# Reordering of the mixer's norm tail and first query units: last gate chunk's tap sum on VectorE, a second std buffer, filler matmuls, interleaved query passes

A Trainium2 kernel in raw Bass, reviewed for correctness before it was run.

## The reference

~~~python
import jax, jax.numpy as jnp
from jax import lax
import numpy as np
D_MODEL = 1024
BATCH = 1
SEQ = 512
DEPTH = 1
DEC_BATCH = 1
DEC_SEQ = 32
PAST_LEN = 512
CHUNK = 64
MIX_WIDTH = D_MODEL
WIDTH_A = MIX_WIDTH // 2
WIDTH_B = MIX_WIDTH - WIDTH_A
IN_COLS = 3 * WIDTH_A + 2 * WIDTH_B
CONV_A = 3
CONV_B = 31
N_KEYS = 128
N_EXPERTS = N_KEYS * N_KEYS
PEER_HEADS = 8
PEER_TOPK = 16
D_KEY = 128
PEER_BLOCK = 128
EPS = 1e-6
kernel_name = 'hymba_style_conv_hybrid_peer_stream_step'
def rmsnorm(x, g):
    xf = x.astype(jnp.float32)
    y = xf * lax.rsqrt(jnp.mean(xf * xf, axis=-1, keepdims=True) + EPS)
    return (y * g.astype(jnp.float32)).astype(x.dtype)
def layernorm(x, g, b):
    xf = x.astype(jnp.float32)
    mu = jnp.mean(xf, axis=-1, keepdims=True)
    xc = xf - mu
    y = xc * lax.rsqrt(jnp.mean(xc * xc, axis=-1, keepdims=True) + EPS)
    return (y * g.astype(jnp.float32) + b.astype(jnp.float32)).astype(x.dtype)
def causal_dwconv(hist, x, w):
    k = w.shape[0]
    xp = jnp.concatenate([hist.astype(x.dtype), x], axis=1)
    y = lax.conv_general_dilated(xp, w[:, None, :].astype(x.dtype), window_strides=(1,), padding='VALID',
                                 dimension_numbers=('NWC', 'WIO', 'NWC'), feature_group_count=x.shape[-1])
    return y, xp[:, -(k - 1):]
def token_mixers(xn, hist_a, hist_b, w_in, conv_a_w, conv_b_w, conv_b_b, conv_norm_g, conv_norm_b,
                 out_norm_a_g, out_norm_b_g, w_out):
    proj = jnp.einsum('bld,de->ble', xn, w_in)
    h_a, c_a, b_a, v_b, g_b = jnp.split(
        proj, [WIDTH_A, 2 * WIDTH_A, 3 * WIDTH_A, 3 * WIDTH_A + WIDTH_B], axis=-1)
    conv_out_a, new_a = causal_dwconv(hist_a, c_a * h_a, conv_a_w)
    y_a = rmsnorm(b_a * conv_out_a, out_norm_a_g)
    glu = v_b * jax.nn.sigmoid(g_b)
    conv_out_b, new_b = causal_dwconv(hist_b, glu, conv_b_w)
    z = jax.nn.silu(layernorm(conv_out_b + conv_b_b.astype(glu.dtype), conv_norm_g, conv_norm_b))
    y_b = rmsnorm(z, out_norm_b_g)
    y = jnp.einsum('ble,ed->bld', jnp.concatenate([y_a, y_b], axis=-1), w_out)
    return y, new_a, new_b
def peer_tokens(xt, w_q, sub_keys, u_experts, v_experts):
    q = jnp.einsum('td,de->te', xt, w_q).reshape(xt.shape[0], PEER_HEADS, 2, D_KEY)
    s = jnp.einsum('thpc,hpkc->thpk', q, sub_keys).astype(jnp.float32)
    s1, i1 = lax.top_k(s[:, :, 0], PEER_TOPK)
    s2, i2 = lax.top_k(s[:, :, 1], PEER_TOPK)
    cand = (s1[..., :, None] + s2[..., None, :]).reshape(xt.shape[0], PEER_HEADS, PEER_TOPK * PEER_TOPK)
    top_s, j = lax.top_k(cand, PEER_TOPK)
    e = (jnp.take_along_axis(i1, j // PEER_TOPK, axis=-1) * N_KEYS
         + jnp.take_along_axis(i2, j % PEER_TOPK, axis=-1))
    gate = jax.nn.softmax(top_s, axis=-1).astype(xt.dtype)
    u = jnp.take(u_experts, e, axis=0)
    v = jnp.take(v_experts, e, axis=0)
    act = jax.nn.gelu(jnp.einsum('td,thkd->thk', xt, u), approximate=False)
    return jnp.einsum('thk,thkd->td', gate * act, v)
def peer(xn, w_q, sub_keys, u_experts, v_experts):
    n, l, d = xn.shape
    t = n * l
    xt = xn.reshape(t, d)
    fn = lambda blk: peer_tokens(blk, w_q, sub_keys, u_experts, v_experts)
    if t % PEER_BLOCK == 0 and t > PEER_BLOCK:
        out = lax.map(fn, xt.reshape(t // PEER_BLOCK, PEER_BLOCK, d)).reshape(t, d)
    else:
        out = fn(xt)
    return out.reshape(n, l, d)
def trunk(x, hist_a, hist_b, norm_mix_g, w_in, conv_a_w, conv_b_w, conv_b_b, conv_norm_g, conv_norm_b,
          out_norm_a_g, out_norm_b_g, w_out, norm_ffn_g, w_q, sub_keys, u_experts, v_experts, final_norm_g):
    new_a, new_b = [], []
    for layer in range(DEPTH):
        y, ha, hb = token_mixers(rmsnorm(x, norm_mix_g[layer]), hist_a[layer], hist_b[layer], w_in[layer],
                                 conv_a_w[layer], conv_b_w[layer], conv_b_b[layer], conv_norm_g[layer],
                                 conv_norm_b[layer], out_norm_a_g[layer], out_norm_b_g[layer], w_out[layer])
        h = x + y
        x = h + peer(rmsnorm(h, norm_ffn_g[layer]), w_q[layer], sub_keys[layer], u_experts[layer], v_experts[layer])
        new_a.append(ha)
        new_b.append(hb)
    return rmsnorm(x, final_norm_g), jnp.stack(new_a), jnp.stack(new_b)
def setup_inputs(seed: int = 0) -> dict:
    key = jax.random.key(seed)
    ks = jax.random.split(key, 20)
    f32 = jnp.float32
    def nrm(k, shape, scale):
        return jax.random.normal(k, shape, f32) * scale
    def gain(k, shape):
        return 1.0 + 0.05 * jax.random.normal(k, shape, f32)
    return {
        'x_prompt': nrm(ks[0], (BATCH, SEQ, D_MODEL), 1.0),
        'x_sample': nrm(ks[1], (DEC_BATCH, DEC_SEQ, D_MODEL), 1.0),
        'cache_conv_a': nrm(ks[2], (DEPTH, DEC_BATCH, CONV_A - 1, WIDTH_A), 1.0),
        'cache_conv_b': nrm(ks[3], (DEPTH, DEC_BATCH, CONV_B - 1, WIDTH_B), 1.0),
        'norm_mix_g': gain(ks[4], (DEPTH, D_MODEL)),
        'w_in': nrm(ks[5], (DEPTH, D_MODEL, IN_COLS), D_MODEL ** -0.5),
        'conv_a_w': nrm(ks[6], (DEPTH, CONV_A, WIDTH_A), CONV_A ** -0.5),
        'conv_b_w': nrm(ks[7], (DEPTH, CONV_B, WIDTH_B), CONV_B ** -0.5),
        'conv_b_b': nrm(ks[8], (DEPTH, WIDTH_B), 0.02),
        'conv_norm_g': gain(ks[9], (DEPTH, WIDTH_B)),
        'conv_norm_b': nrm(ks[10], (DEPTH, WIDTH_B), 0.02),
        'out_norm_a_g': gain(ks[11], (DEPTH, WIDTH_A)),
        'out_norm_b_g': gain(ks[12], (DEPTH, WIDTH_B)),
        'w_out': nrm(ks[13], (DEPTH, MIX_WIDTH, D_MODEL), MIX_WIDTH ** -0.5),
        'norm_ffn_g': gain(ks[14], (DEPTH, D_MODEL)),
        'w_q': nrm(ks[15], (DEPTH, D_MODEL, PEER_HEADS * 2 * D_KEY), D_MODEL ** -0.5),
        'sub_keys': nrm(ks[16], (DEPTH, PEER_HEADS, 2, N_KEYS, D_KEY), D_KEY ** -0.5),
        'u_experts': nrm(ks[17], (DEPTH, N_EXPERTS, D_MODEL), D_MODEL ** -0.5),
        'v_experts': nrm(ks[18], (DEPTH, N_EXPERTS, D_MODEL), PEER_HEADS ** -0.5),
        'final_norm_g': gain(ks[19], (D_MODEL,)),
    }
def reference(x_prompt, x_sample, cache_conv_a, cache_conv_b, norm_mix_g, w_in, conv_a_w, conv_b_w, conv_b_b,
              conv_norm_g, conv_norm_b, out_norm_a_g, out_norm_b_g, w_out, norm_ffn_g, w_q, sub_keys,
              u_experts, v_experts, final_norm_g):
    zeros_a = jnp.zeros((DEPTH, x_prompt.shape[0], CONV_A - 1, WIDTH_A), x_prompt.dtype)
    zeros_b = jnp.zeros((DEPTH, x_prompt.shape[0], CONV_B - 1, WIDTH_B), x_prompt.dtype)
    y_prompt, conv_a_prompt, conv_b_prompt = trunk(
        x_prompt, zeros_a, zeros_b, norm_mix_g, w_in, conv_a_w, conv_b_w, conv_b_b, conv_norm_g, conv_norm_b,
        out_norm_a_g, out_norm_b_g, w_out, norm_ffn_g, w_q, sub_keys, u_experts, v_experts, final_norm_g)
    y_sample, conv_a_sample, conv_b_sample = trunk(
        x_sample, cache_conv_a, cache_conv_b, norm_mix_g, w_in, conv_a_w, conv_b_w, conv_b_b, conv_norm_g,
        conv_norm_b, out_norm_a_g, out_norm_b_g, w_out, norm_ffn_g, w_q, sub_keys, u_experts, v_experts,
        final_norm_g)
    return (y_prompt, y_sample, conv_a_prompt, conv_b_prompt, conv_a_sample, conv_b_sample)
_drawn_inputs = setup_inputs
def setup_inputs(seed=0):
    import zlib
    import numpy as np
    out = dict(_drawn_inputs(seed))
    spreads = {}
    factors = {'conv_norm_b': 3.316}
    for name, (base, spread) in spreads.items():
        noise = np.random.default_rng([zlib.crc32(name.encode()), seed]).standard_normal(out[name].shape)
        drawn = base * np.exp(spread * noise) if base else spread * noise
        out[name] = __import__('jax').numpy.asarray(drawn.astype(out[name].dtype))
    for name, factor in factors.items():
        out[name] = (out[name] * factor).astype(out[name].dtype)
    return out
~~~

## The kernel before

This version passed the check below.

Parts that the change does not touch are left out, as marked.

~~~python
from contextlib import ExitStack
import concourse.bass as bass
from concourse import mybir
F32 = mybir.dt.float32
F32R = mybir.dt.float32r
U32 = mybir.dt.uint32
I32 = mybir.dt.int32
F16 = mybir.dt.float16
ALU = mybir.AluOpType
ACT = mybir.ActivationFunctionType
AX_X = mybir.AxisListType.X
P = 128
D = 1024
KC = D // P
T_PROMPT, T_SAMPLE = 512, 32
T = T_PROMPT + T_SAMPLE
HALF = T // 2
WIDTH = 512
WC = WIDTH // P
TAPS_A, TAPS_B = 3, 31
HIST_A, HIST_B = TAPS_A - 1, TAPS_B - 1
PAD_A = 2 * HIST_A + T
PAD_B = 2 * HIST_B + T
HEADS, TOPK, NKEYS = 8, 16, 128
TILES = T // P
EPS = 1e-6
HALF_D = D // 2
SQ_X = KC
SQ_H = SQ_X + 3 * WC
SQ_Y = SQ_H + KC + 2
Y_PIECES = 4
XQ = KC
RING = 4
N_IN, N_OUT, N_Q = 5 * WC, KC, 2 * HEADS
N_U = NKEYS
N_V = NKEYS
GROUP = 16
GROUPS = N_V // GROUP
QUARTER = 4
QUARTERS = GROUP // QUARTER
GATE_PIECES = 3
OUTPUTS = 2 * KC
FIRST_OUT = N_IN
FIRST_Q = FIRST_OUT + N_OUT
FIRST_U = FIRST_Q + N_Q
FIRST_V = FIRST_U + N_U
N_UNITS = FIRST_V + N_V
GATE_UP = 2.0 ** 14
GATHERED = 160
DENSE = T - GATHERED
TILE_AT = tuple(t * P for t in range(TILES))
DTILES = TILES - 1
PACKED = GATHERED - P
PACKED_AT = T - PACKED
PARTS = P // PACKED
PACKED_HEADS = HEADS // PARTS
GT = 32
GTS = DENSE // GT
BATCH = 4
BATCHES = GT // BATCH
U_BEFORE = 17
U_AFTER = N_U // RING - U_BEFORE - GTS
LOW_LAP = FIRST_V // RING
WHOLE = HEADS * TOPK
SLOTS = WHOLE + PACKED_HEADS * TOPK
GATE_ROWS = TILES * HEADS + PACKED_HEADS
ROWS_RING = 8
EARLY_HEADS = 2
DOTS_FIRST = (0,) + 7 * (2,)
DOTS_DENSE = (0, 8) + 6 * (11,)
DOTS_PACKED = 8
DOTS_A_GROUP = 5
DOTS_EARLY = sum(DOTS_FIRST) + sum(DOTS_DENSE) + DOTS_PACKED
DOTS_BEFORE = DOTS_EARLY + GTS * DOTS_A_GROUP
FIRST_SUM, LAST_SUM = 3, N_V - 8
AHEAD = 3
MADE_AHEAD = AHEAD + 1
WARM_UP = 12
def value_slot(m):
    return (m + WHOLE) % SLOTS
def sums_until(v):
    return SLOTS * (min(max(v + 1, FIRST_SUM), LAST_SUM) - FIRST_SUM) // (LAST_SUM - FIRST_SUM)
FIRST_FETCH = FIRST_Q + 7
DOTS_AT = ((0, 0), (6, 0), (9, 4), (14, 14), (24, 22), (72, 88), (78, DOTS_EARLY),
# ... lines 85 to 94 left out
PARAMS = {}
N_PARAMS = 0
# ... lines 97 to 101 left out
CACHE_A = WC * 2 * HIST_A
N_CACHE = CACHE_A + WC * 2 * HIST_B
def build(nc, stream, x_t, params, sub_keys, u_rows, v_rows, final_g, y_dense, y_rows, caches):
    gates_dram = nc.dram_tensor("gates_dram", (GTS, P, NKEYS, GT), F32, kind="Internal").ap()
    acts_dram = nc.dram_tensor("acts_dram", (N_U // QUARTER, P, QUARTER * DENSE), F32, kind="Internal").ap()
    with ExitStack() as ctx:
        def sb_in(stack, name, shape, dt=F32):
            return stack.enter_context(nc.sbuf_tensor(name, shape, dt))
        def sb(name, shape, dt=F32):
            return sb_in(ctx, name, shape, dt)
        def sem(name):
            return ctx.enter_context(nc.semaphore(name))
# ... lines 114 to 211 left out
        ps_unit = ctx.enter_context(nc.psum_tensor("ps_unit", [P, 4, 512], F32))
        ps_misc = ctx.enter_context(nc.psum_tensor("ps_misc", [P, 4, 512], F32))
# ... lines 214 to 228 left out
        late_out_done = sem("late_out_done")
        hid_made = sem("hid_made")
        sum_done = sem("sum_done")
        std_made = sem("std_made")
        sq_added = sem("sq_added")
        a_added = sem("a_added")
        silu_added = sem("silu_added")
        rstd_made = sem("rstd_made")
        nrm_made = sem("nrm_made")
        mov_hi_made = sem("mov_hi_made")
        mov_lo_made = sem("mov_lo_made")
        low_odd_made = sem("low_odd_made")
        in_scaled = sem("in_scaled")
# ... lines 242 to 299 left out
        def halves(ap):
            return ap.rearrange("p (a b) -> p a b", a=2)
        def half(ap, a):
            return ap[:, a * HALF:(a + 1) * HALF]
        def dense_psum(j):
# ... lines 305 to 316 left out
        def wait_split(engine, lap, j, by_dve):
            if by_dve:
                engine.wait_ge(low_made, RING * (lap - LOW_LAP) + j + 1)
            else:
                engine.wait_ge(hi_made, RING * lap + j + 1)
                engine.wait_ge(lo_made, RING * lap + j + 1)
        def unit_psum(j):
            return ps_unit[:, 2 * (j % 2):2 * (j % 2) + 2, 0:HALF]
        def sum_psum(pair_of_banks):
            return ps_misc[:, 2 * pair_of_banks:2 * pair_of_banks + 2, 0:HALF]
        def tap_product(c, k):
            at = (k + TAPS_A * (c % 2)) * PAD_A
            return nrm[:].rearrange("p k t -> p (k t)")[:, at:at + HIST_A + T]
        tap_sums = [ps_misc[:, 2 * n:2 * n + 2, :].rearrange("p b n -> p (b n)")[:, 0:HIST_B + T] for n in range(2)]
        def out_psum(q):
            return sum_psum(q - 2) if q in (2, 3) else unit_psum(q)
        @block.sync
        def _(sp):
            def load(lap, j, by_dve=False):
                if not (isinstance(lap, int) and lap == 0):
                    wait_split(sp, lap - 1, j, by_dve)
                src = stream[bass.ds(RING * lap + j, 1)].rearrange("a p n -> p (a n)")
                sp.dma_start(raw[:, j, :], src).then_inc(raw_in[j], 16)
            def load_acts(quarter, s):
                for n in range(2):
# ... lines 342 to 410 left out
        def _(pool):
# ... lines 412 to 426 left out
            def step(ins):
                ins.then_inc(pool_step, 1)
                steps[0] += 1
                pool.wait_ge(pool_step, steps[0])
            def times(out, a, b):
                return nc.gpsimd.tensor_tensor(out, a, b, ALU.mult)
            def plus(out, a, b):
                return nc.gpsimd.tensor_tensor(out, a, b, ALU.add)
            rstd_2 = std[:]
            pool.wait_ge(lo_made, 1)
            split_low(0, 1)
            for u in range(N_IN):
                if u == 0:
                    split_low(0, 2)
                    split_low(0, 3)
                    pool.wait_ge(rstd_made, 1)
                elif 1 < u < N_IN - 1:
                    split_low((u + 2) // RING, (u + 2) % RING)
                if u == 2:
                    step(times(rstd_2, rstd[:], rstd[:]))
                c, part = (u - 2 * WC) // 3, (u - 2 * WC) % 3
                pool.wait_ge(act_took, u + 1)
                if u == 0:
                    continue
                if u < 2 * WC:
                    times(proj[:, u], proj[:, u], rstd[:]).then_inc(in_scaled, 1)
                    continue
                h, cc, b = (proj[:, 2 * WC + 3 * c + n] for n in range(3))
                if part == 1:
                    step(times(h, h, rstd_2))
                    pool.wait_ge(pads_ready, 1)
                    times(pad_a[:, c, HIST_A:HIST_A + T_PROMPT], h[:, 0:T_PROMPT], cc[:, 0:T_PROMPT])
                    times(pad_a[:, c, 2 * HIST_A + T_PROMPT:PAD_A], h[:, T_PROMPT:T],
                          cc[:, T_PROMPT:T]).then_inc(pad_a_made, 1)
                if part == 2:
                    times(b, b, rstd[:]).then_inc(pool_step, 1)
                    pool.wait_ge(taps_made, c + 1)
                    taps = [tap_product(c, k) for k in range(TAPS_A)]
                    plus(taps[0], taps[0], taps[1]).then_inc(pool_step, 1)
                    steps[0] += 2
                    pool.wait_ge(pool_step, steps[0])
                    plus(h[:, 0:T_PROMPT], taps[0][:, 0:T_PROMPT], taps[2][:, 0:T_PROMPT])
                    step(plus(h[:, T_PROMPT:T], taps[0][:, HIST_A + T_PROMPT:], taps[2][:, HIST_A + T_PROMPT:]))
                    times(h, h, b).then_inc(ya_made, 1)
            def fetch(n):
                table, s = (u_rows, n) if n < SLOTS else (v_rows, value_slot(n - SLOTS))
                if n == 0:
                    pool.wait_ge(rows_turned, 2)
                if n <= WHOLE and n % TOPK == 0:
                    pool.wait_ge(expert_made, n // TOPK + 1)
                if n >= ROWS_RING:
                    pool.wait_ge(row_used, n - ROWS_RING + 1)
                nc.gpsimd.indirect_dma_start(
                    out=rows[:, n % ROWS_RING, :], out_offset=None, in_=table,
# ... lines 481 to 483 left out
            for u in range(N_IN + 1, FIRST_U):
# ... lines 485 to 487 left out
                if u == FIRST_Q + 2:
                    for a in range(2):
                        if a == 1:
                            split_low(u // RING, u % RING)
                        for k in range(1, KC, 2):
                            pool.wait_ge(mov_hi_made, (2 + a) * KC + k + 1)
                            pool.wait_ge(nrm_made, a * KC + k + 1)
                            nc.gpsimd.tensor_tensor(half(mov_lo[:, k], a), half(nrm[:, k], a),
# ... lines 496 to 499 left out
                if u == FIRST_OUT + RING:
                    for c in range(1, WC):
                        pool.wait_ge(sq_made, SQ_X + 2 * WC + c + 1)
                        ins = plus(sq[:, 0], sq[:, 0], sq[:, c])
                        if c < WC - 1:
# ... lines 505 to 514 left out
        def _(pe):
            def unit(lap, j, hi, lo):
                u = RING * lap + j
                pe.wait_ge(hi_made, u + 1)
                pe.wait_ge(lo_made, u + 1)
                out = unit_psum(j)
                for k in range(KC):
                    for n, (w, m) in enumerate(((w_hi, hi), (w_hi, lo), (w_lo, hi))):
                        for a in range(2):
                            last = nc.tensor.matmul(out[:, a, :], w[:, j, k * P:(k + 1) * P],
                                                    m[:, k, a * HALF:(a + 1) * HALF],
                                                    start=(k == 0 and n == 0), stop=(k == KC - 1 and n == 2))
                last.then_inc(unit_done, 1)
            def channel_sum(src, ks, chunks, to, n_sq=None):
                for k in ks:
                    if n_sq is not None:
                        pe.wait_ge(sq_made, n_sq + k + 1)
                    for a in range(2):
                        last = nc.tensor.matmul(sum_psum(to)[:, a, :], ones[:], src(k)[:, a * HALF:(a + 1) * HALF],
                                                start=(k == 0), stop=(k == chunks - 1))
                    if k == chunks - 1:
                        last.then_inc(sum_done, 1)
            def total(squares, n, last_made, to, halves_of=(0, 1)):
                for src, last_one in ((squares[:, 0], False), (squares[:, KC - 1], True)):
                    if last_one:
# ... lines 540 to 546 left out
            def first_units():
                def passes(j, w, m, k, first=False, last=False):
                    for a in range(2):
                        ins = nc.tensor.matmul(unit_psum(j)[:, a, :], w[:, j, k * P:(k + 1) * P], half(m[:, k], a),
                                               start=first, stop=last)
                    return ins
                pe.wait_ge(hi_made, 1)
                for k in range(KC):
                    pe.wait_ge(mov_hi_made, k + 1)
                    passes(0, w_hi, mov_hi, k, first=(k == 0))
                    if k > 0:
# ... lines 558 to 588 left out
            with pe.Fori(1, N_IN // RING) as lap:
                for j in range(RING):
                    pe.wait_ge(act_took, RING * lap + j - 1)
                    unit(lap, j, mov_hi, mov_lo)
            def out_unit(group, n):
                j = n % RING
                ready = KC + group * WC if n == 0 else None
                u = FIRST_OUT + group * WC + n
                pe.wait_ge(hi_made, u + 1)
                pe.wait_ge(lo_made, u + 1)
                for o in range(2):
                    q = KC * group + 2 * n + o
                    if q in (2, 3):
                        pe.wait_ge(std_made, 5 - q)
                    elif q > 3:
                        pe.wait_ge(dve_took, q - 3 if q < 6 else q - 1)
                    out = out_psum(q)
                    for k in range(WC):
                        if ready and o == 0:
                            pe.wait_ge(mov_hi_made, ready + k + 1)
                            pe.wait_ge(mov_lo_made, ready + k + 1)
                        for m, (w, mov) in enumerate(((w_hi, mov_hi), (w_hi, mov_lo), (w_lo, mov_hi))):
                            for a in range(2):
                                at = (WC * o + k) * P
                                last = nc.tensor.matmul(out[:, a, :], w[:, j, at:at + P],
                                                        mov[:, WC * group + k, a * HALF:(a + 1) * HALF],
                                                        start=(k == 0 and m == 0), stop=(k == WC - 1 and m == 2))
                    last.then_inc(unit_done if o else out_half_done, 1)
            pe.wait_ge(conv_b_made, WC)
            channel_sum(lambda c: proj[:, 2 * c], range(WC), WC, 0)
            channel_sum(lambda c: sq[:, c], range(WC), WC, 1, SQ_X + WC - 1)
            pe.wait_ge(a_added, 1)
            pe.wait_ge(sq_made, SQ_X + 2 * WC)
            channel_sum(lambda n: sq[:, (WC, KC - 1)[n]], range(2), 2, 0)
            pe.wait_ge(act_took, N_IN)
            out_unit(0, 0)
            out_unit(0, 1)
# ... lines 626 to 630 left out
            for n in range(WC - 1):
                out_unit(1, n)
            pe.wait_ge(hi_made, FIRST_Q)
            pe.wait_ge(lo_made, FIRST_Q)
            for a in range(2):
                for o in range(2):
                    if a == 0:
                        pe.wait_ge(dve_took, OUTPUTS - 3 + o)
                    for k in range(WC):
                        for m, (w, mov) in enumerate(((w_hi, mov_hi), (w_hi, mov_lo), (w_lo, mov_hi))):
                            at = (WC * o + k) * P
                            last = nc.tensor.matmul(unit_psum(o)[:, a, :], w[:, RING - 1, at:at + P],
                                                    half(mov[:, WC + k], a),
                                                    start=(k == 0 and m == 0), stop=(k == WC - 1 and m == 2))
                    last.then_inc(unit_done if a and o else late_out_done, 1)
            total(sq, 2, (sq_made, SQ_H + KC), 0, (0,))
            total(sq, 3, (sq_made, SQ_H + KC + 2), 0, (1,))
            pe.wait_ge(dve_took, OUTPUTS)
            def first_queries():
                for a in range(2):
                    for j in range(2):
                        if a == 0:
                            pe.wait_ge(hi_made, FIRST_Q + j + 1)
                            pe.wait_ge(lo_made, FIRST_Q + j + 1)
                        for k in range(KC):
                            if j == 0:
                                pe.wait_ge(mov_hi_made, (2 + a) * KC + k + 1)
                                if k % 2:
                                    pe.wait_ge(low_odd_made, (a * KC + k) // 2 + 1)
                                else:
                                    pe.wait_ge(mov_lo_made, 2 * KC + (a * KC + k) // 2 + 1)
                            for m, (w, mov) in enumerate(((w_hi, mov_hi), (w_hi, mov_lo), (w_lo, mov_hi))):
                                last = nc.tensor.matmul(unit_psum(j)[:, a, :], w[:, j, k * P:(k + 1) * P],
                                                        half(mov[:, k], a),
                                                        start=(k == 0 and m == 0), stop=(k == KC - 1 and m == 2))
                        if a == 1:
                            last.then_inc(unit_done, 1)
            def head_scores(head, s):
                pe.wait_ge(act_took, N_IN + 2 * head + 2)
                if not (isinstance(head, int) and head == 0):
                    pe.wait_ge(scores_took, head)
                for side in range(2):
                    for t, at in enumerate(TILE_AT):
                        nc.tensor.matmul(ps_misc[:, t // 2, (t % 2) * 256 + side * P:(t % 2) * 256 + side * P + P],
                                         q_ring[:, 2 * s + side, at:at + P], keys[:, 2 * head + side, :],
                                         start=True, stop=True)
                    part, at = (head % PARTS) * PACKED, (head // PARTS) * 2 * NKEYS + side * NKEYS
                    last = nc.tensor.matmul(ps_misc[part:part + PACKED, 2, at:at + NKEYS],
                                            q_ring[:, 2 * s + side, PACKED_AT:T], keys[:, 2 * head + side, :],
                                            start=True, stop=True)
                last.then_inc(scores_done, 1)
            first_queries()
            pe.wait_ge(ident_made, 2)
            pe.wait_ge(nrm_made, 2 * KC)
            for bank in (0, 2):
                for k in range(KC):
                    if bank == 2:
                        pe.wait_ge(packed_copied, 1)
# ... lines 689 to 691 left out
            def q_unit(n):
                u = FIRST_Q + n
                pe.wait_ge(hi_made, u + 1)
                pe.wait_ge(lo_made, u + 1)
                for a in range(2):
                    if n == 2:
                        pe.wait_ge(act_took, N_IN + 1)
                    elif a == 0:
                        pe.wait_ge(q_half_took, n - 2)
                    else:
                        pe.wait_ge(act_took, N_IN + n)
                    for k in range(KC):
                        for m, (w, mov) in enumerate(((w_hi, mov_hi), (w_hi, mov_lo), (w_lo, mov_hi))):
                            last = nc.tensor.matmul(ps_unit[:, a, 0:HALF], w[:, u % RING, k * P:(k + 1) * P],
                                                    half(mov[:, k], a), start=(k == 0 and m == 0),
                                                    stop=(k == KC - 1 and m == 2))
                    last.then_inc(unit_done if a else q_half_done, 1)
            for n in range(2, RING):
                q_unit(n)
# ... lines 711 to 787 left out
            def value_unit(lap, j, opening=False):
# ... lines 789 to 799 left out
                for t in range(DTILES):
                    for h in range(2):
                        last = value_half(j, t, h, prod_hi, w_lo)
                last.then_inc(unit_done, 1)
            pe.wait_ge(rows_in_made, 4)
            for j in range(RING):
# ... lines 806 to 809 left out
            for t, halves_done in ((0, (0, 1)), (1, (0, 1)), (2, (0,)), (2, (1,))):
                for j in range(RING):
                    if t == 0:
                        wait_split(pe, N_UNITS // RING - 1, j, True)
                        pe.wait_ge(prod_lo_made, N_V - RING + j + 1)
                    for m, w in ((prod_hi, w_hi), (prod_lo, w_hi), (prod_hi, w_lo)):
# ... lines 816 to 819 left out
        def _(act):
            def split_high(lap, j):
                lap, j = lap + j // RING, j % RING
                act.wait_ge(raw_in[j], 16 * (lap + 1))
                if not (isinstance(lap, int) and lap == 0):
                    act.wait_ge(unit_done, RING * (lap - 1) + j + 1)
                nc.scalar.activation(w_hi[:, j, :], raw[:, j, :], ACT.Copy).then_inc(hi_made, 1)
            def take(lap, j, out, func=ACT.Copy):
                act.wait_ge(unit_done, RING * lap + j + 1)
                nc.scalar.activation(halves(out), unit_psum(j % RING), func).then_inc(act_took, 1)
            def root(n, to, scale):
                act.wait_ge(sum_done, n)
                nc.scalar.activation(halves(std[:]), sum_psum(to), ACT.Sqrt, bias=eps[:], scale=scale).then_inc(std_made, 1)
            act.dma_start(par[:], params).then_inc(params_in, 16)
            act.wait_ge(consts_made, 2)
            nc.scalar.activation(first_copy[:], eps[:], ACT.Sqrt)
            act.wait_ge(params_in, 16)
            for k in range(KC):
                if k == 1:
                    split_high(0, 0)
                act.wait_ge(x_in[k * XQ // KC], 16)
                nc.scalar.activation(mov_hi[:, k], hid[:, k], ACT.Copy,
                                     scale=par_col("mix_g", k)).then_inc(mov_hi_made, 1)
            nc.scalar.activation(sum_psum(1), halves(hid[:, 0]), ACT.Square).then_inc(sq_made, 1)
            split_high(0, 1)
            for k in range(1, KC):
# ... lines 846 to 850 left out
            def gates_of(c):
                act.wait_ge(in_scaled, 2 * c + 1)
                nc.scalar.activation(proj[:, 2 * c + 1], proj[:, 2 * c + 1], ACT.Sigmoid).then_inc(sigmoid_made, 1)
            def taps_of(c):
                act.wait_ge(pad_a_made, c + 1)
                for k in range(TAPS_A):
                    last = nc.scalar.activation(tap_product(c, k), pad_a[:, c, k:k + HIST_A + T], ACT.Copy,
                                                scale=par_col("conv_a_w", c * TAPS_A + k))
                last.then_inc(taps_made, 1)
            def squares_a(c):
                act.wait_ge(ya_made, c + 1)
                nc.scalar.activation(sq[:, WC + c], proj[:, 2 * WC + 3 * c], ACT.Square).then_inc(sq_made, 1)
            def group_high(c, src, gain):
                nc.scalar.activation(mov_hi[:, c], src, ACT.Copy, scale=gain).then_inc(mov_hi_made, 1)
            for u in range(N_IN):
                c, part = (u - 2 * WC) // 3, (u - 2 * WC) % 3
# ... lines 867 to 878 left out
            first_out = FIRST_OUT // RING
            act.wait_ge(act_took, N_IN)
            for c in range(WC - 1):
                group_high(c, proj[:, 2 * WC + 3 * c], par_col("out_a_g", c))
            for c in range(WC):
                act.wait_ge(centred, c + 1)
                nc.scalar.activation(sq[:, c], proj[:, 2 * c], ACT.Square).then_inc(sq_made, 1)
            act.wait_ge(ya_made, WC)
            group_high(WC - 1, proj[:, 2 * WC + 3 * (WC - 1)], par_col("out_a_g", WC - 1))
            squares_a(WC - 1)
            root(3, 1, 1.0 / WIDTH)
            split_high(first_out, 2)
            split_high(first_out, 3)
            act.wait_ge(rstd_made, 2)
            root(4, 0, 1.0 / WIDTH)
            act.wait_ge(cache_made, 1)
            act.dma_start(caches, cache_out[:]).then_inc(cache_saved, 16)
            for c in range(WC):
                act.wait_ge(scaled_b, c + 1)
                nc.scalar.activation(proj[:, 2 * c + 1], proj[:, 2 * c], ACT.Silu, bias=par_col("conv_norm_b", c),
                                     scale=par_col("conv_norm_g", c)).then_inc(silu_made, 1)
            split_high(first_out + 1, 0)
            for c in range(WC):
                act.wait_ge(silu_made, c + 1)
                nc.scalar.activation(sq[:, c], proj[:, 2 * c + 1], ACT.Square).then_inc(sq_made, 1)
            for c in range(WC):
                group_high(WC + c, proj[:, 2 * c + 1], par_col("out_b_g", c))
            split_high(first_out + 1, 1)
            act.wait_ge(rstd_made, 3)
            root(5, 1, 1.0 / WIDTH)
            split_high(first_out + 1, 2)
            split_high(first_out + 1, 3)
            for n in range(KC):
                if n in (2, 4):
                    split_high(FIRST_Q // RING, n // 2 - 1)
# ... lines 914 to 916 left out
            for a in range(2):
                for n in (KC - 2, KC - 1):
                    act.wait_ge(hid_made, n - (KC - 2) + 2 * a + 1)
                    nc.scalar.activation(half(sq[:, n], a), half(hid[:, n], a), ACT.Square).then_inc(sq_made, 1)
            act.wait_ge(rstd_made, 4)
            for a in range(2):
                act.wait_ge(sum_done, 6 + a)
                nc.scalar.activation(half(std[:], a), sum_psum(0)[:, a, :], ACT.Sqrt, bias=eps[:],
                                     scale=1.0 / D).then_inc(std_made, 1)
            for a in range(2):
                if a == 1:
                    split_high(FIRST_Q // RING, 2)
                for k in range(KC):
                    act.wait_ge(nrm_made, a * KC + k + 1)
                    nc.scalar.activation(half(mov_hi[:, k], a), half(nrm[:, k], a), ACT.Copy).then_inc(mov_hi_made, 1)
            def take_scores(head):
                act.wait_ge(scores_done, head + 1)
# ... lines 934 to 1062 left out
            nc.scalar.activation(tile_std[:, t:t + 1], tile_sum[:, t + 1:t + 2], ACT.Sqrt, bias=last_bias[:],
                                 scale=1.0 / D).then_inc(tile_std_made, 1)
            act.wait_ge(y_made, DTILES + 1)
            act.dma_start(y_dense[t * P:DENSE, HALF_D:D], y_sb[:, t, HALF_D:D]).then_inc(y_saved, 16)
        @block.vector
        def _(dve):
            count = {"n": 0, "loop": 0}
            def step(ins):
                ins.then_inc(dve_step, 1)
                count["n"] += 1
            def settle():
                dve.wait_ge(dve_step, count["n"] + count["loop"])
            def settle_for_max():
                settle()
                dve.sem_inc(dve_step, 1)
                count["n"] += 1
            def mov_low(n0, k, src, gain):
                dve.wait_ge(mov_hi_made, n0 + 1)
                nc.vector.scalar_tensor_tensor(out=mov_lo[:, k], in0=src, scalar=gain, in1=mov_hi[:, k].bitcast(F32),
                                               op0=ALU.mult, op1=ALU.subtract).then_inc(mov_lo_made, 1)
            def add_square(squares, k, n_sq=None):
                if n_sq:
                    dve.wait_ge(sq_made, n_sq)
                settle()
                ins = nc.vector.tensor_tensor(squares[:, 0], squares[:, 0], squares[:, k], ALU.add)
                if k == KC - 2:
                    ins.then_inc(sq_added, 1)
                else:
                    step(ins)
            def reciprocal(n, out):
                dve.wait_ge(std_made, n)
                nc.vector.reciprocal(out, std[:]).then_inc(rstd_made, 1)
            dve.wait_ge(params_in, 16)
            nc.vector.memset(pad_a[:, :, 0:HIST_A], 0.0)
            nc.vector.memset(pad_b[:, :, 0:HIST_B], 0.0)
            nc.vector.tensor_copy(pad_a[:, :, HIST_A + T_PROMPT:2 * HIST_A + T_PROMPT],
                                  par_col("hist_a", 0, WC * HIST_A).rearrange("p (c n) -> p c n", c=WC))
            nc.vector.tensor_copy(pad_b[:, :, HIST_B + T_PROMPT:2 * HIST_B + T_PROMPT],
                                  par_col("hist_b", 0, WC * HIST_B).rearrange("p (c n) -> p c n", c=WC)
                                  ).then_inc(pads_ready, 1)
            for k in range(KC):
                dve.wait_ge(x_in[k * XQ // KC], 16)
                mov_low(k, k, hid[:, k], par_col("mix_g", k))
                if k == 0:
                    dve.wait_ge(raw_in[0], 16)
                    dve.wait_ge(hi_made, 1)
                    nc.vector.tensor_tensor(w_lo[:, 0, :], raw[:, 0, :], w_hi[:, 0, :].bitcast(F32),
                                            ALU.subtract).then_inc(lo_made, 1)
            for k in range(1, KC - 1):
                dve.wait_ge(sq_made, k + 1)
# ... lines 1113 to 1143 left out
            for c in range(WC):
                if c == 0:
                    dve.wait_ge(act_took, 1)
                    dve.wait_ge(rstd_made, 1)
                    step(nc.vector.tensor_tensor(proj[:, 0], proj[:, 0], rstd[:], ALU.mult))
                    settle()
# ... lines 1150 to 1152 left out
                nc.vector.tensor_tensor(pad_b[:, c, HIST_B:HIST_B + T_PROMPT], proj[:, 2 * c, 0:T_PROMPT],
                                        proj[:, 2 * c + 1, 0:T_PROMPT], ALU.mult)
                step(nc.vector.tensor_tensor(pad_b[:, c, 2 * HIST_B + T_PROMPT:PAD_B], proj[:, 2 * c, T_PROMPT:T],
                                             proj[:, 2 * c + 1, T_PROMPT:T], ALU.mult))
                settle()
                conv_b(c)
            for c in range(WC - 1):
                mov_low(KC + c, c, proj[:, 2 * WC + 3 * c], par_col("out_a_g", c))
            dve.wait_ge(sum_done, 2)
            for c in range(WC):
                nc.vector.scalar_tensor_tensor(out=halves(proj[:, 2 * c]), in0=sum_psum(0), scalar=-1.0 / WIDTH,
                                               in1=halves(proj[:, 2 * c]), op0=ALU.mult, op1=ALU.add).then_inc(centred, 1)
            for c in range(1, WC - 1):
                dve.wait_ge(sq_made, SQ_X + c + 1)
                ins = nc.vector.tensor_tensor(sq[:, WC], sq[:, WC], sq[:, WC + c], ALU.add)
                if c < WC - 2:
                    step(ins)
                    settle()
            ins.then_inc(a_added, 1)
            mov_low(KC + WC - 1, WC - 1, proj[:, 2 * WC + 3 * (WC - 1)], par_col("out_a_g", WC - 1))
            dve.wait_ge(pad_a_made, WC)
            for pad, hist, at in ((pad_a, HIST_A, 0), (pad_b, HIST_B, CACHE_A)):
                out = cache_out[:, at:at + WC * 2 * hist].rearrange("p (c s n) -> p c s n", c=WC, s=2)
                nc.vector.tensor_copy(out[:, :, 0, :], pad[:, :, T_PROMPT:T_PROMPT + hist])
                last = nc.vector.tensor_copy(out[:, :, 1, :], pad[:, :, 2 * hist + T - hist:2 * hist + T])
            last.then_inc(cache_made, 1)
            rstd_a, rstd_b, part = proj[:, 2 * WC + 1], proj[:, 2 * WC + 2], (proj[:, 2 * WC + 4], proj[:, 2 * WC + 5])
            def add_output(q, factor):
                n = FIRST_OUT + q // 2
                if q % 2:
                    dve.wait_ge(unit_done, n + 1)
                else:
                    dve.wait_ge(out_half_done, q // 2 + 1)
# ... lines 1186 to 1188 left out
                dve.wait_ge(dve_took, q)
                nc.vector.tensor_tensor(halves(hid[:, k]), halves(hid[:, k]), out_psum(q), ALU.add).then_inc(dve_took, 1)
            reciprocal(2, rstd[:])
            dve.wait_ge(rstd_made, 2)
            dve.wait_ge(centred, WC)
            for c in range(WC):
                nc.vector.tensor_tensor(proj[:, 2 * c], proj[:, 2 * c], rstd[:], ALU.mult).then_inc(scaled_b, 1)
            reciprocal(3, rstd_a)
            dve.wait_ge(rstd_made, 3)
            for q in range(KC - 2):
                add_output(q, rstd_a)
            for c in range(WC):
                mov_low(KC + WC + c, WC + c, proj[:, 2 * c + 1], par_col("out_b_g", c))
            for q in range(KC - 2, KC):
                add_output(q, rstd_a)
            reciprocal(4, rstd_b)
            dve.wait_ge(rstd_made, 4)
            settle()
            for q in range(KC, OUTPUTS - 2):
# ... lines 1208 to 1212 left out
            for a in range(2):
                for o in range(2):
                    k = KC - 2 + o
                    if a and o:
                        dve.wait_ge(unit_done, FIRST_Q)
                    else:
                        dve.wait_ge(late_out_done, 2 * a + o + 1)
# ... lines 1220 to 1226 left out
                    nc.vector.tensor_tensor(half(hid[:, k], a), half(hid[:, k], a), half(part[o], a),
                                            ALU.add).then_inc(hid_made, 1)
                dve.wait_ge(sq_made, SQ_H + KC - 1 + 2 * a)
                nc.vector.tensor_tensor(half(sq[:, 0], a), half(sq[:, 0], a), half(sq[:, KC - 2], a),
                                        ALU.add).then_inc(sq_added, 1)
            dve.wait_ge(hid_made, 4)
            for a in range(2):
                dve.wait_ge(std_made, 5 + a)
                rstd_f = ps_misc[:, 2 + a, 0:HALF]
                nc.vector.reciprocal(rstd_f, half(std[:], a)).then_inc(rstd_made, 1)
                dve.wait_ge(rstd_made, 5 + a)
                for k in range(KC):
                    nc.vector.scalar_tensor_tensor(out=half(nrm[:, k], a), in0=half(hid[:, k], a),
                                                   scalar=par_col("ffn_g", k), in1=rstd_f,
                                                   op0=ALU.mult, op1=ALU.mult).then_inc(nrm_made, 1)
                    if k % 2:
                        dve.wait_ge(mov_hi_made, (2 + a) * KC + k)
                        dve.wait_ge(nrm_made, a * KC + k)
                        nc.vector.tensor_tensor(half(mov_lo[:, k - 1], a), half(nrm[:, k - 1], a),
                                                half(mov_hi[:, k - 1], a).bitcast(F32),
                                                ALU.subtract).then_inc(mov_lo_made, 1)
            dve.wait_ge(iota_made, 1)
            dve.wait_ge(mov_lo_made, 3 * KC)
            dve.wait_ge(low_odd_made, KC)
            dve.wait_ge(ident_made, 2)
            nc.vector.tensor_copy(ident_half[:], ident[:])
            nc.vector.tensor_copy(twice_iota[:], iota_i[:].unsqueeze(2).broadcast_to([P, P, 2]))
            LOWEST = -3.0e38
# ... lines 1255 to 1515 left out
def kernel(x_prompt, x_sample, cache_conv_a, cache_conv_b, norm_mix_g, w_in, conv_a_w, conv_b_w, conv_b_b,
# ... lines 1517 to 1548 left out
    ins = [nc.dram_tensor(name, a.shape, mybir.dt.from_np(a.dtype), kind="ExternalInput").ap()
           for name, a in arrays.items()]
    y_dense = nc.dram_tensor("y_dense", (DENSE, D), F32, kind="ExternalOutput").ap()
    y_rows = nc.dram_tensor("y_rows", (GATHERED, D), F32, kind="ExternalOutput").ap()
    caches = nc.dram_tensor("caches", (P, N_CACHE), F32, kind="ExternalOutput").ap()
# ... lines 1554 to 1562 left out
~~~

## The change

The change shortens the stretches where TensorE waits, and so keeps it warm. VectorE takes the three-tap sum of the last A-branch chunk from GpSimd, the A-branch standard deviation gets its own buffer in a dead chunk of `proj`, and the cache copies move off the critical path. Small filler matmuls run before the sums of squares and before the first query units. Those query units are reissued as interleaved high and low passes over both units, so that each pass starts as soon as its operand chunk exists, and the second half's FFN reciprocal is computed early.

~~~diff
--- before.py
+++ after.py
@@ -74,8 +74,10 @@
 DOTS_BEFORE = DOTS_EARLY + GTS * DOTS_A_GROUP
 FIRST_SUM, LAST_SUM = 3, N_V - 8
 AHEAD = 3
 MADE_AHEAD = AHEAD + 1
+BUSY_MIDDLE = 4
+BUSY_FFN = 12
 WARM_UP = 12
 def value_slot(m):
     return (m + WHOLE) % SLOTS
 def sums_until(v):
@@ -231,8 +233,9 @@
         sum_done = sem("sum_done")
         std_made = sem("std_made")
         sq_added = sem("sq_added")
         a_added = sem("a_added")
+        taps_added = sem("taps_added")
         silu_added = sem("silu_added")
         rstd_made = sem("rstd_made")
         nrm_made = sem("nrm_made")
         mov_hi_made = sem("mov_hi_made")
@@ -329,8 +332,9 @@
             return nrm[:].rearrange("p k t -> p (k t)")[:, at:at + HIST_A + T]
         tap_sums = [ps_misc[:, 2 * n:2 * n + 2, :].rearrange("p b n -> p (b n)")[:, 0:HIST_B + T] for n in range(2)]
         def out_psum(q):
             return sum_psum(q - 2) if q in (2, 3) else unit_psum(q)
+        std_a = proj[:, N_IN - 2]
         @block.sync
         def _(sp):
             def load(lap, j, by_dve=False):
                 if not (isinstance(lap, int) and lap == 0):
@@ -458,8 +462,13 @@
                     times(pad_a[:, c, HIST_A:HIST_A + T_PROMPT], h[:, 0:T_PROMPT], cc[:, 0:T_PROMPT])
                     times(pad_a[:, c, 2 * HIST_A + T_PROMPT:PAD_A], h[:, T_PROMPT:T],
                           cc[:, T_PROMPT:T]).then_inc(pad_a_made, 1)
                 if part == 2:
+                    if c == WC - 1:
+                        step(times(b, b, rstd[:]))
+                        pool.wait_ge(taps_added, 1)
+                        times(h, h, b).then_inc(ya_made, 1)
+                        continue
                     times(b, b, rstd[:]).then_inc(pool_step, 1)
                     pool.wait_ge(taps_made, c + 1)
                     taps = [tap_product(c, k) for k in range(TAPS_A)]
                     plus(taps[0], taps[0], taps[1]).then_inc(pool_step, 1)
@@ -524,8 +533,11 @@
                             last = nc.tensor.matmul(out[:, a, :], w[:, j, k * P:(k + 1) * P],
                                                     m[:, k, a * HALF:(a + 1) * HALF],
                                                     start=(k == 0 and n == 0), stop=(k == KC - 1 and n == 2))
                 last.then_inc(unit_done, 1)
+            def keep_busy(out, times):
+                for n in range(times):
+                    nc.tensor.matmul(out, ones[:], ones[:], start=True, stop=True)
             def channel_sum(src, ks, chunks, to, n_sq=None):
                 for k in ks:
                     if n_sq is not None:
                         pe.wait_ge(sq_made, n_sq + k + 1)
@@ -615,8 +627,10 @@
                                                         start=(k == 0 and m == 0), stop=(k == WC - 1 and m == 2))
                     last.then_inc(unit_done if o else out_half_done, 1)
             pe.wait_ge(conv_b_made, WC)
             channel_sum(lambda c: proj[:, 2 * c], range(WC), WC, 0)
+            pe.wait_ge(act_took, N_IN)
+            keep_busy(ps_unit[:, 0, 0:P], BUSY_MIDDLE)
             channel_sum(lambda c: sq[:, c], range(WC), WC, 1, SQ_X + WC - 1)
             pe.wait_ge(a_added, 1)
             pe.wait_ge(sq_made, SQ_X + 2 * WC)
             channel_sum(lambda n: sq[:, (WC, KC - 1)[n]], range(2), 2, 0)
@@ -646,26 +660,41 @@
             total(sq, 2, (sq_made, SQ_H + KC), 0, (0,))
             total(sq, 3, (sq_made, SQ_H + KC + 2), 0, (1,))
             pe.wait_ge(dve_took, OUTPUTS)
             def first_queries():
-                for a in range(2):
+                for j in range(2):
+                    pe.wait_ge(hi_made, FIRST_Q + j + 1)
+                    pe.wait_ge(lo_made, FIRST_Q + j + 1)
+                def pass_of(j, a, k, w, mov, first=False, last=False):
+                    return nc.tensor.matmul(unit_psum(j)[:, a, :], w[:, j, k * P:(k + 1) * P], half(mov[:, k], a),
+                                            start=first, stop=last)
+                def high_passes(j, a, k):
+                    if j == 0:
+                        pe.wait_ge(mov_hi_made, (2 + a) * KC + k + 1)
+                    pass_of(j, a, k, w_hi, mov_hi, first=(k == 0))
+                    pass_of(j, a, k, w_lo, mov_hi)
+                def low_pass(j, a, k):
+                    if j == 0:
+                        if k % 2:
+                            pe.wait_ge(low_odd_made, (a * KC + k) // 2 + 1)
+                        else:
+                            pe.wait_ge(mov_lo_made, 2 * KC + (a * KC + k) // 2 + 1)
+                    return pass_of(j, a, k, w_hi, mov_lo, last=(k == KC - 1))
+                for k in range(KC):
                     for j in range(2):
-                        if a == 0:
-                            pe.wait_ge(hi_made, FIRST_Q + j + 1)
-                            pe.wait_ge(lo_made, FIRST_Q + j + 1)
-                        for k in range(KC):
-                            if j == 0:
-                                pe.wait_ge(mov_hi_made, (2 + a) * KC + k + 1)
-                                if k % 2:
-                                    pe.wait_ge(low_odd_made, (a * KC + k) // 2 + 1)
-                                else:
-                                    pe.wait_ge(mov_lo_made, 2 * KC + (a * KC + k) // 2 + 1)
-                            for m, (w, mov) in enumerate(((w_hi, mov_hi), (w_hi, mov_lo), (w_lo, mov_hi))):
-                                last = nc.tensor.matmul(unit_psum(j)[:, a, :], w[:, j, k * P:(k + 1) * P],
-                                                        half(mov[:, k], a),
-                                                        start=(k == 0 and m == 0), stop=(k == KC - 1 and m == 2))
-                        if a == 1:
-                            last.then_inc(unit_done, 1)
+                        high_passes(j, 0, k)
+                    for j in range(2):
+                        if k > 0:
+                            low_pass(j, 0, k - 1)
+                for j in range(2):
+                    low_pass(j, 0, KC - 1)
+                for k in range(KC + 3):
+                    for j, kj in ((0, k), (1, k - 3)):
+                        if 0 <= kj < KC:
+                            high_passes(j, 1, kj)
+                            last = low_pass(j, 1, kj)
+                            if kj == KC - 1:
+                                last.then_inc(unit_done, 1)
             def head_scores(head, s):
                 pe.wait_ge(act_took, N_IN + 2 * head + 2)
                 if not (isinstance(head, int) and head == 0):
                     pe.wait_ge(scores_took, head)
@@ -678,8 +707,9 @@
                     last = nc.tensor.matmul(ps_misc[part:part + PACKED, 2, at:at + NKEYS],
                                             q_ring[:, 2 * s + side, PACKED_AT:T], keys[:, 2 * head + side, :],
                                             start=True, stop=True)
                 last.then_inc(scores_done, 1)
+            keep_busy(ps_unit[:, 0, 0:P], BUSY_FFN)
             first_queries()
             pe.wait_ge(ident_made, 2)
             pe.wait_ge(nrm_made, 2 * KC)
             for bank in (0, 2):
@@ -826,11 +856,11 @@
                 nc.scalar.activation(w_hi[:, j, :], raw[:, j, :], ACT.Copy).then_inc(hi_made, 1)
             def take(lap, j, out, func=ACT.Copy):
                 act.wait_ge(unit_done, RING * lap + j + 1)
                 nc.scalar.activation(halves(out), unit_psum(j % RING), func).then_inc(act_took, 1)
-            def root(n, to, scale):
+            def root(n, to, scale, out=std):
                 act.wait_ge(sum_done, n)
-                nc.scalar.activation(halves(std[:]), sum_psum(to), ACT.Sqrt, bias=eps[:], scale=scale).then_inc(std_made, 1)
+                nc.scalar.activation(halves(out[:]), sum_psum(to), ACT.Sqrt, bias=eps[:], scale=scale).then_inc(std_made, 1)
             act.dma_start(par[:], params).then_inc(params_in, 16)
             act.wait_ge(consts_made, 2)
             nc.scalar.activation(first_copy[:], eps[:], ACT.Sqrt)
             act.wait_ge(params_in, 16)
@@ -888,12 +918,9 @@
             squares_a(WC - 1)
             root(3, 1, 1.0 / WIDTH)
             split_high(first_out, 2)
             split_high(first_out, 3)
-            act.wait_ge(rstd_made, 2)
-            root(4, 0, 1.0 / WIDTH)
-            act.wait_ge(cache_made, 1)
-            act.dma_start(caches, cache_out[:]).then_inc(cache_saved, 16)
+            root(4, 0, 1.0 / WIDTH, out=std_a)
             for c in range(WC):
                 act.wait_ge(scaled_b, c + 1)
                 nc.scalar.activation(proj[:, 2 * c + 1], proj[:, 2 * c], ACT.Silu, bias=par_col("conv_norm_b", c),
                                      scale=par_col("conv_norm_g", c)).then_inc(silu_made, 1)
@@ -903,8 +930,10 @@
                 nc.scalar.activation(sq[:, c], proj[:, 2 * c + 1], ACT.Square).then_inc(sq_made, 1)
             for c in range(WC):
                 group_high(WC + c, proj[:, 2 * c + 1], par_col("out_b_g", c))
             split_high(first_out + 1, 1)
+            act.wait_ge(cache_made, 1)
+            act.dma_start(caches, cache_out[:]).then_inc(cache_saved, 16)
             act.wait_ge(rstd_made, 3)
             root(5, 1, 1.0 / WIDTH)
             split_high(first_out + 1, 2)
             split_high(first_out + 1, 3)
@@ -1088,11 +1117,11 @@
                 if k == KC - 2:
                     ins.then_inc(sq_added, 1)
                 else:
                     step(ins)
-            def reciprocal(n, out):
+            def reciprocal(n, out, src=std):
                 dve.wait_ge(std_made, n)
-                nc.vector.reciprocal(out, std[:]).then_inc(rstd_made, 1)
+                nc.vector.reciprocal(out, src[:]).then_inc(rstd_made, 1)
             dve.wait_ge(params_in, 16)
             nc.vector.memset(pad_a[:, :, 0:HIST_A], 0.0)
             nc.vector.memset(pad_b[:, :, 0:HIST_B], 0.0)
             nc.vector.tensor_copy(pad_a[:, :, HIST_A + T_PROMPT:2 * HIST_A + T_PROMPT],
@@ -1155,10 +1184,18 @@
                 step(nc.vector.tensor_tensor(pad_b[:, c, 2 * HIST_B + T_PROMPT:PAD_B], proj[:, 2 * c, T_PROMPT:T],
                                              proj[:, 2 * c + 1, T_PROMPT:T], ALU.mult))
                 settle()
                 conv_b(c)
-            for c in range(WC - 1):
-                mov_low(KC + c, c, proj[:, 2 * WC + 3 * c], par_col("out_a_g", c))
+            dve.wait_ge(taps_made, WC)
+            taps, h = [tap_product(WC - 1, k) for k in range(TAPS_A)], proj[:, 2 * WC + 3 * (WC - 1)]
+            step(nc.vector.tensor_tensor(taps[0], taps[0], taps[1], ALU.add))
+            settle()
+            dve.wait_ge(pad_a_made, WC)
+            nc.vector.tensor_tensor(h[:, T_PROMPT:T], taps[0][:, HIST_A + T_PROMPT:], taps[2][:, HIST_A + T_PROMPT:],
+                                    ALU.add)
+            nc.vector.tensor_tensor(h[:, 0:T_PROMPT], taps[0][:, 0:T_PROMPT], taps[2][:, 0:T_PROMPT],
+                                    ALU.add).then_inc(taps_added, 1)
+            mov_low(KC, 0, proj[:, 2 * WC], par_col("out_a_g", 0))
             dve.wait_ge(sum_done, 2)
             for c in range(WC):
                 nc.vector.scalar_tensor_tensor(out=halves(proj[:, 2 * c]), in0=sum_psum(0), scalar=-1.0 / WIDTH,
                                                in1=halves(proj[:, 2 * c]), op0=ALU.mult, op1=ALU.add).then_inc(centred, 1)
@@ -1168,15 +1205,10 @@
                 if c < WC - 2:
                     step(ins)
                     settle()
             ins.then_inc(a_added, 1)
-            mov_low(KC + WC - 1, WC - 1, proj[:, 2 * WC + 3 * (WC - 1)], par_col("out_a_g", WC - 1))
-            dve.wait_ge(pad_a_made, WC)
-            for pad, hist, at in ((pad_a, HIST_A, 0), (pad_b, HIST_B, CACHE_A)):
-                out = cache_out[:, at:at + WC * 2 * hist].rearrange("p (c s n) -> p c s n", c=WC, s=2)
-                nc.vector.tensor_copy(out[:, :, 0, :], pad[:, :, T_PROMPT:T_PROMPT + hist])
-                last = nc.vector.tensor_copy(out[:, :, 1, :], pad[:, :, 2 * hist + T - hist:2 * hist + T])
-            last.then_inc(cache_made, 1)
+            for c in range(1, WC):
+                mov_low(KC + c, c, proj[:, 2 * WC + 3 * c], par_col("out_a_g", c))
             rstd_a, rstd_b, part = proj[:, 2 * WC + 1], proj[:, 2 * WC + 2], (proj[:, 2 * WC + 4], proj[:, 2 * WC + 5])
             def add_output(q, factor):
                 n = FIRST_OUT + q // 2
                 if q % 2:
@@ -1192,9 +1224,15 @@
             dve.wait_ge(rstd_made, 2)
             dve.wait_ge(centred, WC)
             for c in range(WC):
                 nc.vector.tensor_tensor(proj[:, 2 * c], proj[:, 2 * c], rstd[:], ALU.mult).then_inc(scaled_b, 1)
-            reciprocal(3, rstd_a)
+            dve.wait_ge(pad_a_made, WC)
+            for pad, hist, at in ((pad_a, HIST_A, 0), (pad_b, HIST_B, CACHE_A)):
+                out = cache_out[:, at:at + WC * 2 * hist].rearrange("p (c s n) -> p c s n", c=WC, s=2)
+                nc.vector.tensor_copy(out[:, :, 0, :], pad[:, :, T_PROMPT:T_PROMPT + hist])
+                last = nc.vector.tensor_copy(out[:, :, 1, :], pad[:, :, 2 * hist + T - hist:2 * hist + T])
+            last.then_inc(cache_made, 1)
+            reciprocal(3, rstd_a, std_a)
             dve.wait_ge(rstd_made, 3)
             for q in range(KC - 2):
                 add_output(q, rstd_a)
             for c in range(WC):
@@ -1229,14 +1267,18 @@
                 dve.wait_ge(sq_made, SQ_H + KC - 1 + 2 * a)
                 nc.vector.tensor_tensor(half(sq[:, 0], a), half(sq[:, 0], a), half(sq[:, KC - 2], a),
                                         ALU.add).then_inc(sq_added, 1)
             dve.wait_ge(hid_made, 4)
+            def rstd_half(a):
+                dve.wait_ge(std_made, 5 + a)
+                nc.vector.reciprocal(ps_misc[:, 2 + a, 0:HALF], half(std[:], a)).then_inc(rstd_made, 1)
+            rstd_half(0)
             for a in range(2):
-                dve.wait_ge(std_made, 5 + a)
                 rstd_f = ps_misc[:, 2 + a, 0:HALF]
-                nc.vector.reciprocal(rstd_f, half(std[:], a)).then_inc(rstd_made, 1)
                 dve.wait_ge(rstd_made, 5 + a)
                 for k in range(KC):
+                    if a == 0 and k == KC - 2:
+                        rstd_half(1)
                     nc.vector.scalar_tensor_tensor(out=half(nrm[:, k], a), in0=half(hid[:, k], a),
                                                    scalar=par_col("ffn_g", k), in1=rstd_f,
                                                    op0=ALU.mult, op1=ALU.mult).then_inc(nrm_made, 1)
                     if k % 2:
~~~

## The check

The check is the build for the chip, then a run in the instruction-level simulator with its race detector on. The run must end, and the outputs must be finite and agree with the reference within bounds. The ways it can end:

A. it passes
B. a data race: two accesses to the same memory (SBUF, PSUM or DRAM) that nothing orders, a PSUM bank conflict among them
C. a semaphore race: a wait that different increments can meet, or an increment or clear that is not ordered with a wait and can change what the wait sees
D. deadlock or hang: instructions wait on each other for ever, whether the build finds the cycle, the simulator stops, or the run times out
E. NaN or inf turns up in an output or on the way
F. wrong values: finite, but they differ from the reference by more than the check allows
G. a read of memory that was never written or still holds another tile's data, or an access out of bounds
H. the build refuses the kernel: no space, an operand or instruction that the hardware rules do not allow, or a check of the builder such as low-precision accumulation
I. the chip stops the program with an error

## The review, before the run

**`std_a` = `proj[:, 18]`.** N_IN is 20, and 18 = 2*WC + 3*3 + 1, so this is the `cc` chunk of c=3.
- Its last reader is GpSimd's `pad_a` product. ACT runs `root(4, ..., out=std_a)` after `act.wait_ge(pad_a_made, c + 1)` for c=3 and `act.wait_ge(ya_made, WC)`, so the overwrite is ordered.
- The dropped `act.wait_ge(rstd_made, 2)` protected `std`, which root(4) no longer writes.
- root(5) writes `std` again after `rstd_made` 3, which follows reciprocal(2) on VectorE.
- TensorE's `std_made` 5-q waits (3 for q=2, 2 for q=3) still match the order root(3), root(4).

**Last chunk's taps on VectorE.**
- It waits `taps_made` 4, adds taps 0 and 1 through `step`/`settle`, and waits `pad_a_made` 4 before overwriting `h`. `taps_added` sits on the second write, and VectorE completes in order.
- GpSimd scales `b` through `step` (one increment, one count), waits `taps_added`, multiplies and raises `ya_made`. The `continue` skips nothing else in the body.
- Slices match the old ones: 514:546 into 512:544, and 0:512.

**Cycles.**
- VectorE now needs `taps_made` 4 before centring. The old GpSimd path needed it before `ya_made` 4, and no `taps_of` call appears after ACT's input loop, so it lies inside that loop. The old VectorE code at this point already waited for `mov_hi_made` increments made after the loop.
- GpSimd's later splits are delayed until VectorE's convolution ends, but only the output units need them.

**`mov_lo_made` order.** It is still c = 0, 1, 2, 3, so the KC+k+1 waits hold. Moving c=1 and c=2 behind `a_added`, where c=3 already stood, creates no cycle: `mov_hi_made` KC+4 needs `centred` and `ya_made`, both reached earlier.

**Cache copies.** They run on VectorE after `scaled_b` and before reciprocal(3). ACT waits `cache_made` after its Silu work and before `rstd_made` 3, so neither engine waits on the other in a ring. The wait that ACT lost earlier is covered by `scaled_b`.

**Filler matmuls.**
- The first four write `ps_unit` bank 0 after `act_took` 20, when every input unit has been evacuated.
- The twelve follow both FFN totals. The second needs the squares gated by `hid_made` 4, so VectorE has read all late outputs, and `dve_took` 16 follows too.
- The next user of bank 0 is TensorE with `start=True`. The Trainium skill (PSUM — Partial Sum Buffer) limits that clear to its own bank, and no other group is open there.

**`first_queries`.**
- Each (j, a) owns one bank: 0, 1, 2 or 3. Each gets 8 x 3 passes, with start on the first high pass at k=0 and stop on the low pass at k=7.
- Only j=0 waits for operands, and j=1 always follows at the same k (immediately for a=0, three steps later for a=1).
- Low waits: even k gives 17..20, then 21..24; odd k gives 1..4, then 5..8. Both match the producers.
- `unit_done` goes to 29 at step 7 and 30 at step 10, each after the last read of its weight slot. ACT then reads banks 0-1 while TensorE writes bank 3.
- The early wait for both weight slots is satisfiable: their splits precede the FFN operands on ACT and GpSimd.

**`rstd_half(1)` at a=0, k=6.** ACT makes `std_made` 6 without needing any `nrm` chunk. Bank 3 of `ps_misc` was last read before `std_made` 4. `rstd_made` stays 5, then 6, and the a=1 loop waits for 6. The Trainium skill (VectorE: DVE Perf Modes) warns that the DRAIN does not make a read-after-write on one engine safe, and here a wait orders it.

**Numerics.** The three-tap sum keeps its association. The query sums only change the order of fp32 additions; a near tie in top-k is the remaining exposure.

**Least trusted.** The later reads of `pad_a` and `pad_b`: allocations are not shown, and a buffer sharing that memory would have to be ordered after the cache copies, for example by `cache_made`. The visible code shows no such reuse.

A 0.90, B 0.035, C 0.01, D 0.02, E 0.003, F 0.015, G 0.005, H 0.01, I 0.002

Forecast: A.

## The result

The version passed the check. It also gave the right result on a Trainium2 chip.

## Which parts matter

Each of these was run through the same check:

- the change without its part at lines 619 to 682 (from `channel_sum(lambda c: sq[:, c], range(WC), WC, 1, SQ_X + WC - 1)`) of the kernel before: passed the check
- the change without its part at lines 830 to 895 (from `def root(n, to, scale):`) of the kernel before: failed with a data race ("RaceCondition: Single-core race (core 0) / WRITE(caches) without proper synchronization with prior op WRITE(caches) that updates cache_saved to 16, but this WRITE only waited on cache_saved >= 0. Both are SDMA packets (numbered per (queue, engine) ring, over the whole run, in the order their producers registered them): prior is packets on HWDGE queue of Activation (qActDynamicHW) engines 0,1,2,3,4,5,6,7,8,9,10,11,12,13,14,15 (#1 on engine 0); current is packets on HWDGE queue of Activation (qActDynamicHW) engines 0,1,2,3,4,5,6,7,8,9,10,11,12,13,14,15 (#2")

## Why

The full change passed in the simulator and gave the right result on the chip. The orderings below are read from the code; the part runs support only some of them.

**`std_a`.** `proj[:, N_IN - 2]` is chunk 18, the `cc` of c = 3 (8 + 9 + 1). GpSimd reads it last, in the `pad_a` products. VectorE waits `dve.wait_ge(pad_a_made, WC)` before raising `taps_added`, GpSimd waits `taps_added` before the `ya_made` product, and ACT waits `act.wait_ge(ya_made, WC)` before `root(4, 0, 1.0 / WIDTH, out=std_a)`. The later residents of `proj`, `rstd_a`, `rstd_b` and `part`, are chunks 9, 10, 12 and 13.

The removed `act.wait_ge(rstd_made, 2)` kept root(4) from overwriting `std` before `reciprocal(2, rstd[:])` had read it. With a separate output that hazard is gone. Dropping the wait while still writing `std` would have left the two unordered (not run). root(5) writes `std` only after `act.wait_ge(rstd_made, 3)`, which follows reciprocal(2).

**Cache store.** The copies now run on VectorE after the `scaled_b` products. ACT waits `cache_made` after its Silu and group work. Neither `scaled_b` nor the copies need that later ACT work, so no ring forms.

The run without the part at lines 830 to 895 failed with a race between two `WRITE(caches)`. That part holds both the `std_a` output and the removal of the old `act.dma_start(caches, ...)`. Leaving it out keeps the old store beside the new one, and nothing waits for the first before the second. It shows that the new store cannot simply be added while the old one stays. It says nothing of `std_a`: in that version reciprocal(3) would read a chunk root(4) never wrote, but the failure reported was the race.

**Tap sum.** `h` is overwritten only after `pad_a_made` reaches 4, so both GpSimd products have read it. The in-place sum of tap 0 is settled before it is read. If `taps_added` had been raised on the first, 32-column write, nothing would have ordered GpSimd behind the write of the other 512 columns (not run).

**Query passes.** Each (j, a) has its own bank, with 24 passes, one start and one stop. Only j = 0 waits for the `mov_hi` and `mov_lo` chunks; j = 1 comes after it at the same k, at once for a = 0 and three steps later for a = 1. The loop `range(KC + 3)` ends with kj = 7 for j = 1 at k = 10, so `unit_done` reaches 29, then 30. Putting j = 1 ahead would have read `mov_hi` and `mov_lo` without a wait (not run).

**Fillers.** The first four follow `act_took` 20; the twelve follow `dve_took` 16. The next group in that bank opens with a start.

The run without the part at lines 619 to 682 passed. The other parts therefore do not need the fillers or the new pass order to pass this check.

**Early reciprocal.** `rstd_half(1)` waits `std_made` 6. ACT raises 5 and 6 in one loop that waits only on `sum_done`, before it needs any `nrm` chunk. `rstd_made` still counts 5, then 6.

The evidence does not settle whether each wait is needed, nor whether any part saves time.

## On a chip

The version was run on a Trainium2 chip and gave the right result, so values and completion are settled for that run. Whether the fillers do their job stays open: the Trainium skill (TensorE: Matmul & The Clock Gate) ties the array's clock to recent activity, but no timing is shown. A missing wait whose condition happened to be met in time on that run would also go unnoticed there; for ordering, the evidence is the simulator's race detector and the code.

## The review in hindsight

The forecast was right. The deciding step was to tie each removed wait to the buffer it had protected: "The dropped `act.wait_ge(rstd_made, 2)` protected `std`, which root(4) no longer writes." The same was done for the lifetime of chunk 18 and for the query banks, with counts that agree with the code.

The place named as least trusted was later reuse of `pad_a` and `pad_b` memory after the cache copies moved. The passing run showed no such conflict. The part run pointed to a nearer matter, which the review did not raise: that the old `caches` store had truly been removed when the new one was added. The diff shows both lines, so it could be closed by reading.

One wording is loose. "Bank 3 of `ps_misc` was last read before `std_made` 4" should say that the read by root(5) is the instruction that raises `std_made` to 4. The conclusion is unaffected.

## What to carry to other kernels

When a store or copy is moved, check that the old place is gone and that the semaphore's count is unchanged: the part run that kept both `caches` stores failed with a write-write race. When a wait is dropped because a value gets its own buffer, name every buffer the wait protected, then find the last reader of the storage taken over and the chain of waits that reaches the new writer. A part run that fails on a leftover duplicate does not test the other edits removed with it.
